# A change to a kernel

A Trainium2 kernel in Tile. Each change is traced through the code before it is run; then its result is given, and at the end why.

## The inputs

From the reference program:

~~~python
D_MODEL = 1024
BATCH = 1
SEQ = 512
DEPTH = 1
MEM_LEN = 256
MIX_WIDTH = D_MODEL
HGRN_WIDTH = MIX_WIDTH // 2
MLSTM_WIDTH = MIX_WIDTH - HGRN_WIDTH
HGRN_HEADS = 4
HGRN_HEAD_DIM = HGRN_WIDTH // HGRN_HEADS
MLSTM_HEADS = 4
MLSTM_HEAD_DIM = MLSTM_WIDTH // MLSTM_HEADS
CONV_WIDTH = 5
XATTN_HEADS = 4
XATTN_HEAD_DIM = D_MODEL // XATTN_HEADS
D_FF = 4 * D_MODEL
CHUNK = 64
NORM_EPS = 1e-6
MLSTM_FGATE_BIAS = 3.0
IN_SPLITS = (HGRN_WIDTH, HGRN_WIDTH, HGRN_WIDTH, HGRN_WIDTH, HGRN_WIDTH,
             MLSTM_WIDTH, MLSTM_WIDTH, MLSTM_WIDTH, MLSTM_WIDTH,
             MLSTM_HEADS, MLSTM_HEADS, MLSTM_HEADS, MLSTM_HEADS)
D_IN = 5 * HGRN_WIDTH + 4 * MLSTM_WIDTH + 4 * MLSTM_HEADS
kernel_name = "bidir_hgrn2_mlstm_hybrid_encoder"
_drawn_inputs = setup_inputs
def setup_inputs(seed: int = 0) -> dict:
    key = jax.random.key(seed)
    ks = jax.random.split(key, 20)
    def nrm(k, shape, scale):
        return jax.random.normal(k, shape, jnp.float32) * scale
    def gain(k, shape):
        return 1.0 + 0.05 * jax.random.normal(k, shape, jnp.float32)
    fgate_offset = jnp.concatenate([jnp.zeros((D_IN - 2 * MLSTM_HEADS,), jnp.float32),
                                    jnp.full((2 * MLSTM_HEADS,), MLSTM_FGATE_BIAS, jnp.float32)])
    return {
        "x": nrm(ks[0], (BATCH, SEQ, D_MODEL), 1.0),
        "mem": nrm(ks[1], (BATCH, MEM_LEN, D_MODEL), 1.0),
        "norm_mix": gain(ks[2], (DEPTH, D_MODEL)),
        "norm_xattn": gain(ks[3], (DEPTH, D_MODEL)),
        "norm_mem": gain(ks[4], (DEPTH, D_MODEL)),
        "norm_mlp": gain(ks[5], (DEPTH, D_MODEL)),
        "norm_final": gain(ks[6], (D_MODEL,)),
        "w_in": nrm(ks[7], (DEPTH, D_MODEL, D_IN), D_MODEL ** -0.5),
        "b_in": nrm(ks[8], (DEPTH, D_IN), 0.02) + fgate_offset,
        "hgrn_lb_logits": nrm(ks[9], (2, DEPTH, HGRN_WIDTH), 0.5),
        "hgrn_norm": gain(ks[10], (DEPTH, HGRN_WIDTH)),
        "mlstm_conv_w": nrm(ks[11], (DEPTH, CONV_WIDTH, 2 * MLSTM_WIDTH), CONV_WIDTH ** -0.5),
        "mlstm_conv_b": nrm(ks[12], (DEPTH, 2 * MLSTM_WIDTH), 0.02),
        "mlstm_norm": gain(ks[13], (DEPTH, MLSTM_WIDTH)),
        "w_out": nrm(ks[14], (DEPTH, MIX_WIDTH, D_MODEL), MIX_WIDTH ** -0.5),
        "w_xq": nrm(ks[15], (DEPTH, D_MODEL, D_MODEL), D_MODEL ** -0.5),
        "w_xkv": nrm(ks[16], (DEPTH, D_MODEL, 2 * D_MODEL), D_MODEL ** -0.5),
        "w_xo": nrm(ks[17], (DEPTH, D_MODEL, D_MODEL), D_MODEL ** -0.5),
        "w_up": nrm(ks[18], (DEPTH, D_MODEL, D_FF), D_MODEL ** -0.5),
        "w_down": nrm(ks[19], (DEPTH, D_FF, D_MODEL), D_FF ** -0.5),
    }
def setup_inputs(seed=0):
    import zlib
    import numpy as np
    out = dict(_drawn_inputs(seed))
    spreads = {}
    factors = {'norm_xattn': 8.0,
     'norm_mem': 8.0,
     'hgrn_norm': 2.713,
     'mlstm_conv_b': 8.0,
     'mlstm_norm': 3.136,
     'norm_mlp': 6.197}
    for name, (base, spread) in spreads.items():
        noise = np.random.default_rng([zlib.crc32(name.encode()), seed]).standard_normal(out[name].shape)
        drawn = base * np.exp(spread * noise) if base else spread * noise
        out[name] = __import__('jax').numpy.asarray(drawn.astype(out[name].dtype))
    for name, factor in factors.items():
        out[name] = (out[name] * factor).astype(out[name].dtype)
    return out
~~~

## The kernel

This version passes the check below.

~~~python
from contextlib import ExitStack
from itertools import chain
import numpy as np
import concourse.bass as bass
import concourse.tile as tile
from concourse import mybir
from concourse._compat import with_exitstack
F32 = mybir.dt.float32
F32R = mybir.dt.float32r
U8 = mybir.dt.uint8
AF = mybir.ActivationFunctionType
ALU = mybir.AluOpType
AX = mybir.AxisListType
PSUM = bass.MemoryType.PSUM
P = 128
S = 512
D = 1024
M = 256
KT = D // P
NT = S // P
NH = 4
EPS = 1e-6
NEG = -1.0e30
KSCALE = float(128 ** -0.5)
XSCALE = float(256 ** -0.5)
V_XATTN, V_MEM, V_MLP = 0, 8, 16
V_Q, V_FF, V_FB, V_G = 24, 28, 32, 36
V_MQK, V_MO, V_GATE = 40, 48, 52
V_HN, V_MN = 53, 57
V_CW, V_CB, V_LB = 61, 101, 109
NV = 117
C_ID, C_MF, C_MB, C_SEL, NC1 = 0, 128, 256, 384, 392
C_INC, C_SUF, C_ISUF, C_PRE, C_ONE = 0, 128, 256, 384, 512
NC_ = NC1 + 640
LEVELS = (1, 2, 4, 8, 16, 32, 64)
def _split_order():
    def d(m, c0, n):
        return [("d", m, 0, c0 + P * i) for i in range(n)]
    def t(m, k0, c0, n=4):
        return [("t", m, k0 + 2 * i, c0) for i in range(n)]
    seq = t("in", 0, 1536) + [("d", "gate", 0, 0)]
    for g in (0, 512, 1024, 2048):
        seq += d("in", g, 2)
    for g in (0, 512, 1024):
        seq += d("in", g + 256, 2)
    seq += d("in", 2560, 2) + d("in", 3072, 2) + d("in", 2304, 2)
    seq += t("in", 0, 3584) + d("in", 4096, 2) + d("in", 4352, 2)
    seq += d("in", 2816, 2) + d("in", 3328, 2)
    seq += d("kv", 0, 8) + t("kv", 0, 1024) + t("kv", 0, 1536)
    seq += t("out", 0, 0) + t("out", 0, 512)
    seq += d("xq", 0, 8)
    seq += t("xo", 0, 0) + t("xo", 0, 512)
    for f in range(4):
        for j in range(4):
            seq += d("up", 1024 * f + P * j, 1) + d("up", 1024 * f + P * (j + 4), 1)
        for g in range(2):
            seq += [("t", "down", 8 * f + 2 * g + k, c) for k in (0, 4) for c in (0, 512)]
    return seq
SEQ = _split_order()
SIDX = {key: i for i, key in enumerate(SEQ)}
@with_exitstack
def trunk(ctx: ExitStack, tc: tile.TileContext, x, mem, wpk, vec, cst, lmask, rmask, rows, out):
    nc = tc.nc
    big = ctx.enter_context(tc.tile_pool(name="big", bufs=1))
    sb = ctx.enter_context(tc.tile_pool(name="sb", bufs=1))
    psm = ctx.enter_context(tc.tile_pool(name="psm", bufs=4, space=PSUM))
    pss = ctx.enter_context(tc.tile_pool(name="pss", bufs=4, space=PSUM))
    v, sc, gp, pe = nc.vector, nc.scalar, nc.gpsimd, nc.tensor
    cnt = [0]
    def nm(s):
        cnt[0] += 1
        return f"{s}_{cnt[0]}"
    def T(tag, w, bufs, dt=F32):
        return (sb if w == 516 else big).tile([P, w], dt, tag=tag, name=nm(tag), bufs=bufs)
    def mmb():
        return psm.tile([P, 512], F32, tag="mm", name=nm("mm"))
    def smb():
        return pss.tile([P, 512], F32, tag="sm", name=nm("sm"))
    def tiny(w):
        return sb.tile([P, w], F32, tag=f"tiny{w}", name=nm("tiny"), bufs=2 if w == 8 else 6)
    def ap(t, off, *dims):
        a = t[:, :]
        return bass.AP(a.tensor, a.offset + off, [list(a.ap[0])] + [list(d) for d in dims])
    A16 = lambda: T("as", 2560, 2)
    A4 = lambda dt=F32: T("a4", 1024, 10, dt)
    T2 = lambda: T("t2", 516, 5)
    G4 = lambda dt=F32: T("gate", 1024, 2, dt)
    RG = lambda: T("rg", 1024, 1)
    VV = lambda: T("vv", 516, 8)
    XT = lambda: [T("xT", 4096, 2, F32R) for _ in range(2)]
    YT1 = lambda dt=F32R: T("yT", 1024, 8, dt)
    hl = lambda t: (t[:, 0:512], t[:, 512:1024])
    cs = sb.tile([P, NC1], F32, name="cs")
    vc = sb.tile([P, NV], F32, name="vc")
    lm = sb.tile([P, len(LEVELS) * P], U8, name="lm")
    ident = cs[:, C_ID:C_ID + P]
    grow1 = RG()
    xin = [A16(), A16()]
    xtile = [xin[t // 2][:, (t % 2) * 1024:(t % 2) * 1024 + 1024] for t in range(4)]
    misc = sb.tile([P, 64], F32, name="misc")
    nh = misc[:, 0:1]
    nh0 = misc[:, 1:2]
    gp.memset(nh0, -0.5)
    sc.activation(nh, nh0, AF.Copy)
    def load_x(t):
        nc.sync.dma_start(out=xtile[t], in_=x[t * P:t * P + P, :])
    load_x(0)
    nc.scalar.dma_start(out=grow1[0:1, :], in_=rows[0:1, :])
    nc.scalar.dma_start(out=cs, in_=cst[:, 0:NC1])
    one1 = misc[0:1, 63:64]
    gp.memset(one1, 1.0)
    gmix = [mmb(), mmb()]
    for g in range(2):
        pe.matmul(gmix[g], lhsT=one1.to_broadcast([1, P]), rhs=grow1[0:1, g * 512:g * 512 + 512], start=True, stop=True)
    def small_setup():
        lmf = A4()
        nc.sync.dma_start(out=vc, in_=vec)
        nc.sync.dma_start(out=lmf[:, 0:len(LEVELS) * P], in_=lmask)
        v.tensor_copy(lm, lmf[:, 0:len(LEVELS) * P])
        le, lr = tiny(8), tiny(8)
        lg = vc[:, V_LB:V_LB + 8]
        v.tensor_tensor(out=le, in0=lg, in1=lg, op=ALU.subtract)
        sc.activation(le, le, AF.Exp)
        v.reciprocal(lr, le)
        v.tensor_tensor(out=le, in0=le, in1=lr, op=ALU.mult)
        v.tensor_tensor(out=lb[:, 0:8], in0=le, in1=le, op=ALU.subtract)
        v.tensor_scalar(out=lb[:, 8:16], in0=lb[:, 0:8], scalar1=-1.0, scalar2=1.0, op0=ALU.mult, op1=ALU.add)
        v.tensor_copy(selr, cs[:, C_SEL:C_SEL + 8])
        v.tensor_scalar(out=negb, in0=vc[:, V_FF:V_FF + 8], scalar1=-1.0, scalar2=None, op0=ALU.mult)
    selr = sb.tile([P, 8], F32R, name="selr")
    lb = misc[:, 10:26]
    negb = misc[:, 2:10]
    def rstd_of(ss, w, n):
        ms = tiny(w)
        v.tensor_scalar(out=ms, in0=ss, scalar1=1.0 / n, scalar2=EPS, op0=ALU.mult, op1=ALU.add)
        r = tiny(w)
        gp.tensor_tensor(out=r, in0=ms, in1=nh.to_broadcast([P, w]), op=ALU.pow)
        return r, ms
    chains = []
    turn = [0]
    rate = [1]
    def tick():
        for _ in range(rate[0]):
            tick1()
    def tick1():
        if chains:
            turn[0] += 1
            g = chains[turn[0] % min(2, len(chains))]
            try:
                next(g)
            except StopIteration:
                chains.remove(g)
    def drain():
        while chains:
            tick()
    st_tiles, hl_tiles = {}, {}
    def load(i):
        if i >= len(SEQ) or i in st_tiles or SEQ[i][1] == "down":
            return
        t = T("st", 1024, 3)
        nc.sync.dma_start(out=t, in_=wpk[i])
        st_tiles[i] = t
    def split(i):
        if i >= len(SEQ) or i in hl_tiles or SEQ[i][1] == "down":
            return
        load(i)
        s = st_tiles[i]
        hi, lo = T("wh", 1024, 3, F32R), T("wl", 1024, 3, F32R)
        split_out(hi, lo, s)
        hl_tiles[i] = (hi, lo)
    def weights(key):
        i = SIDX[key]
        with (tc.high_priority() if i > 2 else ExitStack()):
            for n in range(i, i + 3):
                split(n)
            load(i + 3)
        return hl_tiles[i]
    def split_out(dst_hi, dst_lo, src):
        sc.activation(dst_hi, src, AF.Copy)
        v.tensor_tensor(out=dst_lo, in0=src, in1=dst_hi.bitcast(F32), op=ALU.subtract)
    def mm3(ps, ah, al, bh, bl, first, last):
        pe.matmul(ps, lhsT=ah, rhs=bh, start=first, stop=False)
        pe.matmul(ps, lhsT=ah, rhs=bl, start=False, stop=False)
        pe.matmul(ps, lhsT=al, rhs=bh, start=False, stop=last)
    def xk(tiles, n=512):
        o = []
        for k in range(8):
            t = tiles[k // 4]
            b = (k % 4) * 2 * n
            o.append((t[:, b:b + n], t[:, b + n:b + 2 * n]))
        return o
    def proj_d(mat, c0, xs, n=512, count=2):
        for j in range(count):
            wh, wl = weights(("d", mat, 0, c0 + P * j))
            ps = mmb()
            for k in range(8):
                z = slice(k * P, k * P + P)
                mm3(ps[:, :n], wh[:, z], wl[:, z], xs[k][0], xs[k][1], k == 0, k == 7)
                if k == 3:
                    tick()
            yield ps
            tick()
    def proj_t(mat, k0, c0, xs, ntile=4, pre=None, late=False):
        acc = [mmb() for _ in range(ntile)]
        def part(t, q, w):
            for k in range(2):
                kk = 2 * q + k
                xh, xl = xs[kk][0][:, t * P:t * P + P], xs[kk][1][:, t * P:t * P + P]
                z = slice(k * 512, k * 512 + 512)
                mm3(acc[t], xh, xl, w[0][:, z], w[1][:, z], kk == 0, kk == 7)
        for q in range(2 if late else 3):
            w = weights(("t", mat, k0 + 2 * q, c0))
            for t in range(ntile):
                part(t, q, w)
                if t % 2 == 1:
                    tick()
        if pre is not None:
            pre()
        tail = [(q, weights(("t", mat, k0 + 2 * q, c0))) for q in range(2 if late else 3, 4)]
        for t in range(ntile):
            for q, w in tail:
                part(t, q, w)
            yield t, acc[t]
            if t % 2 == 1:
                tick()
    xT = XT()
    load(0)
    load_x(1)
    load_x(2)
    load(1)
    load_x(3)
    junk = G4()
    for t in range(4):
        xt = xtile[t]
        ss = tiny(1)
        sc.activation(junk, xt, AF.Square, accum_out=ss)
        r, _ = rstd_of(ss, 1, D)
        with tc.high_priority():
            for g in range(2):
                xg = xt[:, g * 512:g * 512 + 512]
                v.scalar_tensor_tensor(out=xg, in0=xg, scalar=r, in1=gmix[g], op0=ALU.mult, op1=ALU.mult)
                ps = smb()
                for k in range(4):
                    pe.transpose(ps[:, k * P:k * P + P], xg[:, k * P:k * P + P], ident)
                p3 = ps[:, :].rearrange("p (k t) -> p k t", t=P)
                split_out(ap(xT[g], t * P, [1024, 4], [1, P]), ap(xT[g], 512 + t * P, [1024, 4], [1, P]), p3)
        if t < 2:
            split(t)
    small_setup()
    xs = xk(xT)
    vh = []
    def bias_row(i):
        b = T2()
        nc.sync.dma_start(out=b[:, 0:512], in_=rows[1 + i // 2:2 + i // 2, (i % 2) * 512:(i % 2) * 512 + 512].to_broadcast([P, 512]))
        return b
    bvh = bias_row(0)
    for t, ps in proj_t("in", 0, 1536, xs):
        d = VV()
        v.tensor_tensor(out=d[:, 0:512], in0=ps, in1=bvh[:, 0:512], op=ALU.add)
        vh.append(d)
    ys = [None] * 8
    def hgrn_evac(p, which, psums, st):
        for j, ps in psums:
            h = 2 * p + j
            if which == 0:
                sg = T2()
                bq = vc[:, V_Q + h:V_Q + h + 1]
                sc.activation(sg[:, 0:512], ps, AF.Sigmoid, bias=bq)
                qt = T2()
                v.scalar_tensor_tensor(out=qt[:, 0:512], in0=ps, scalar=bq, in1=sg[:, 0:512], op0=ALU.add, op1=ALU.mult)
                st[h] = {"q": qt}
            else:
                dr = which - 1
                s_ = st[h]
                if dr == 0:
                    s_["f"], s_["k"] = A4(), A4()
                z = slice(dr * 512, dr * 512 + 512)
                c = dr * 4 + h
                sg = s_["f"][:, z]
                sc.activation(sg, ps, AF.Sigmoid, bias=vc[:, V_FF + c:V_FF + c + 1])
                kk = s_["k"][:, z]
                sc.activation(kk, ps, AF.Sigmoid, bias=negb[:, c:c + 1], scale=-1.0)
                oml, lbc = lb[:, 8 + c:9 + c], lb[:, c:c + 1]
                v.tensor_scalar(out=sg, in0=sg, scalar1=oml, scalar2=lbc, op0=ALU.mult, op1=ALU.add)
                v.tensor_scalar(out=kk, in0=kk, scalar1=oml, scalar2=None, op0=ALU.mult)
    def hgrn_chain(h, s_):
        q, f, k = s_["q"], s_["f"], s_["k"]
        q2 = A4()
        v.tensor_tensor(out=q2[:, 0:512], in0=q[:, 0:512], in1=f[:, 512:1024], op=ALU.mult)
        v.tensor_tensor(out=q2[:, 512:1024], in0=q[:, 0:512], in1=f[:, 0:512], op=ALU.mult)
        A = A16()
        Adiag = ap(A, 0, [512 + P, 4], [1, P])
        kc = T2()
        v.tensor_tensor(out=kc[:, 0:512], in0=k[:, 0:512], in1=k[:, 512:1024], op=ALU.add)
        yield
        ps = smb()
        for w in range(4):
            z = slice(w * P, w * P + P)
            pe.matmul(ps[:, z], lhsT=kc[:, z], rhs=q[:, z], start=True, stop=True)
        sc.activation(Adiag, ps[:, :].rearrange("p (w t) -> p w t", t=P), AF.Copy)
        def kcomb(L):
            t = T2()
            sc.activation(t[:, 0:512].rearrange("p (b e j) -> p b e j", e=2, j=L),
                          ap(k, 0, [2 * L, 512 // (2 * L)], [512 + L, 2], [1, L]), AF.Copy)
            return t
        kc = kcomb(1)
        yield
        for li, L in enumerate(LEVELS):
            ps = smb()
            for w in range(4):
                z = slice(w * P, w * P + P)
                pe.matmul(ps[:, z], lhsT=kc[:, z],
                          rhs=ap(q2, w * P, [2 * L, P // (2 * L)], [512 + L, 2], [1, L]), start=True, stop=True)
            update(q2, k, f, L)
            if L < 64:
                kc = kcomb(2 * L)
            v.copy_predicated(Adiag, lm[:, li * P:li * P + P].unsqueeze(1).to_broadcast([P, 4, P]),
                              ps[:, :].rearrange("p (w t) -> p w t", t=P))
            yield
        ps = smb()
        for b in range(2):
            w0, w1 = slice(b * 256, b * 256 + P), slice(b * 256 + P, b * 256 + 256)
            pe.matmul(ps[:, b * 256 + P:b * 256 + 256], lhsT=k[:, w0], rhs=q2[:, 512 + b * 256 + P:512 + b * 256 + 256], start=True, stop=True)
            pe.matmul(ps[:, b * 256:b * 256 + P], lhsT=k[:, 512 + b * 256 + P:512 + b * 256 + 256], rhs=q2[:, w0], start=True, stop=True)
        sc.activation(ap(A, P, [1024 + 256, 2], [1, P]), ap(ps, P, [256, 2], [1, P]), AF.Copy)
        sc.activation(ap(A, 512, [1024 + 256, 2], [1, P]), ap(ps, 0, [256, 2], [1, P]), AF.Copy)
        update(q2, k, f, 128)
        yield
        for dr in range(2):
            ps = smb()
            for i in range(2):
                if dr == 0:
                    pe.matmul(ps[:, i * 256:i * 256 + 256], lhsT=k[:, i * P:i * P + P], rhs=q2[:, 768:1024], start=True, stop=True)
                else:
                    pe.matmul(ps[:, i * 256:i * 256 + 256], lhsT=k[:, 768 + i * P:768 + i * P + P], rhs=q2[:, 0:256], start=True, stop=True)
            dst = ap(A, 256, [512, 2], [1, 256]) if dr == 0 else ap(A, 1024, [512, 2], [1, 256])
            sc.activation(dst, ps[:, :].rearrange("p (i t) -> p i t", t=256), AF.Copy)
        yield
        ps = smb()
        for t in range(4):
            for s in range(4):
                pe.matmul(ps[:, t * P:t * P + P], lhsT=A[:, s * 512 + t * P:s * 512 + t * P + P],
                          rhs=vh[s][:, h * P:h * P + P], start=(s == 0), stop=(s == 3))
        o = T2()
        sc.activation(o[:, 0:512], ps, AF.Copy)
        yield
        yield from head_out(o, s_["gate"], V_HN + h, h)
    def update(q2, k, f, L):
        nb = 512 // (2 * L)
        if L == 128:
            qa, ta = ap(q2, 0, [896, 2], [1, P]), ap(f, 640, [-384, 2], [0, P])
            v.tensor_tensor(out=qa, in0=qa, in1=ta, op=ALU.mult)
            ka, tb = ap(k, 0, [896, 2], [1, P]), ap(f, 128, [640, 2], [0, P])
            v.tensor_tensor(out=ka, in0=ka, in1=tb, op=ALU.mult)
            return
        qa = ap(q2, 0, [512 + L, 2], [2 * L, nb], [1, L])
        ta = ap(f, 512 + L, [-(512 + L), 2], [2 * L, nb], [0, L])
        v.tensor_tensor(out=qa, in0=qa, in1=ta, op=ALU.mult)
        ka = ap(k, 0, [512 + L, 2], [2 * L, nb], [1, L])
        tb = ap(f, L, [512 - L, 2], [2 * L, nb], [0, L])
        v.tensor_tensor(out=ka, in0=ka, in1=tb, op=ALU.mult)
        if L < 128:
            fa = ap(f, 0, [512, 2], [2 * L, nb])
            fb = ap(f, L, [512, 2], [2 * L, nb])
            v.tensor_tensor(out=fa, in0=fa, in1=fb, op=ALU.mult)
    def head_out(o, gate, gcol, idx):
        junk = T2()
        ss = tiny(4)
        for t in range(4):
            z = slice(t * P, t * P + P)
            sc.activation(junk[:, z], o[:, z], AF.Square, accum_out=ss[:, t:t + 1])
        r, _ = rstd_of(ss, 4, P)
        v.tensor_tensor(out=o[:, 0:512].rearrange("p (t e) -> p t e", e=P),
                        in0=o[:, 0:512].rearrange("p (t e) -> p t e", e=P),
                        in1=r.unsqueeze(2).to_broadcast([P, 4, P]), op=ALU.mult)
        yield
        ps = smb()
        for t in range(4):
            z = slice(t * P, t * P + P)
            pe.transpose(ps[:, z], o[:, z], ident)
        v.scalar_tensor_tensor(out=gate, in0=ps, scalar=vc[:, gcol:gcol + 1], in1=gate, op0=ALU.mult, op1=ALU.mult)
        ys[idx] = hl(YT1())
        split_out(ys[idx][0], ys[idx][1], gate)
        yield
    ml = {}
    def gates_proj():
        gh, gl = weights(("d", "gate", 0, 0))
        ps = mmb()
        for k in range(8):
            z = slice(k * P, k * P + P)
            mm3(ps, gh[:, z], gl[:, z], xs[k][0], xs[k][1], k == 0, k == 7)
        grow = A4()
        sc.activation(grow[:, 0:512], ps, AF.Identity, bias=vc[:, V_GATE:V_GATE + 1])
        ml["grow"] = grow
    def gates_chain():
        grow = ml["grow"]
        ps = smb()
        for t in range(4):
            pe.transpose(ps[:, t * P:t * P + P], grow[:, t * P:t * P + P], ident)
        gt = sb.tile([P, 64], F32, name="gt")
        v.tensor_copy(gt[:, :].rearrange("p (w g h) -> p w g h", g=4, h=4), ap(ps, 0, [P, 4], [32, 4], [1, 4]))
        ig = ap(gt, 0, [16, 4], [1, 8])
        z = ap(gt, 8, [16, 4], [1, 8])
        w3 = lambda t: t[:, :].rearrange("p (w c) -> p w c", c=8)
        az, u, s, s2, pl = tiny(32), tiny(32), tiny(32), tiny(32), tiny(32)
        v.scalar_tensor_tensor(out=w3(az), in0=z, scalar=-1.0, in1=z, op0=ALU.mult, op1=ALU.min)
        sc.activation(u, az, AF.Exp)
        v.tensor_scalar(out=s, in0=u, scalar1=2.0, scalar2=None, op0=ALU.add)
        v.reciprocal(s, s)
        v.tensor_tensor(out=s, in0=s, in1=u, op=ALU.mult)
        v.tensor_tensor(out=s2, in0=s, in1=s, op=ALU.mult)
        v.tensor_scalar(out=pl, in0=s2, scalar1=1.0 / 17, scalar2=1.0 / 15, op0=ALU.mult, op1=ALU.add)
        for n in (13, 11, 9, 7, 5, 3, 1):
            v.tensor_tensor(out=pl, in0=pl, in1=s2, op=ALU.mult)
            v.tensor_scalar(out=pl, in0=pl, scalar1=1.0 / n, scalar2=None, op0=ALU.add)
        v.scalar_tensor_tensor(out=pl, in0=pl, scalar=-2.0, in1=s, op0=ALU.mult, op1=ALU.mult)
        lf = tiny(32)
        v.scalar_tensor_tensor(out=w3(lf), in0=z, scalar=0.0, in1=w3(pl), op0=ALU.min, op1=ALU.add)
        for _ in range(4):
            yield
        tri = A4()
        nc.sync.dma_start(out=tri[:, 0:640], in_=cst[:, NC1:NC_])
        pb = smb()
        for i, c in enumerate((C_INC, C_SUF, C_ISUF, C_PRE, C_ONE)):
            pe.matmul(pb[:, i * 32:i * 32 + 32], lhsT=tri[:, c:c + P], rhs=lf, start=True, stop=True)
        bd = sb.tile([P, 128], F32, name="bd")
        b4 = lambda g, w, dr: bd[:, g * 32 + w * 8 + dr * 4:g * 32 + w * 8 + dr * 4 + 4]
        bg = lambda g, dr: ap(bd, g * 32 + dr * 4, [8, 4], [1, 4])
        pg = lambda i, dr: ap(pb, i * 32 + dr * 4, [8, 4], [1, 4])
        igd = lambda dr: ap(gt, dr * 4, [16, 4], [1, 4])
        for dr in range(2):
            v.tensor_tensor(out=bg(0, dr), in0=igd(dr), in1=pg(2 * dr, dr), op=ALU.subtract)
            v.tensor_tensor(out=bg(1, dr), in0=igd(dr), in1=pg(2 * dr + 1, dr), op=ALU.add)
        tot = lambda w, dr: pb[:, 128 + w * 8 + dr * 4:128 + w * 8 + dr * 4 + 4]
        gp.memset(bd[:, 64:128], 0.0)
        for w in (0, 1):
            v.tensor_tensor(out=b4(2, w, 0), in0=b4(1, w, 0), in1=tot(w + 1, 0), op=ALU.add)
            v.tensor_tensor(out=b4(2, 3 - w, 1), in0=b4(1, 3 - w, 1), in1=tot(2 - w, 1), op=ALU.add)
        v.tensor_tensor(out=b4(3, 0, 0), in0=b4(2, 0, 0), in1=tot(2, 0), op=ALU.add)
        v.tensor_tensor(out=b4(3, 3, 1), in0=b4(2, 3, 1), in1=tot(1, 1), op=ALU.add)
        ml["bd"] = lambda g, w, dr, h: bd[:, g * 32 + w * 8 + dr * 4 + h:g * 32 + w * 8 + dr * 4 + h + 1]
        yield
        lp = A4()
        gp.memset(lp[:, 0:512], 0.0)
        for dr in range(2):
            v.tensor_copy(ap(lp, dr * 32, [P, 4], [1, 4]), ap(lf, dr * 4, [8, 4], [1, 4]))
        ps = smb()
        for t in range(4):
            pe.transpose(ps[:, t * P:t * P + P], lp[:, t * P:t * P + P], ident)
        lrow = grow[:, 512:1024]
        sc.activation(lrow[0:64, 0:512], ps[0:64, :], AF.Copy)
        rm = lp[:, 512:1024]
        nc.sync.dma_start(out=rm[0:64, 0:512], in_=rmask)
        yield
        fm = A4()
        Fr, mr = fm[:, 0:512], fm[:, 512:1024]
        gp.memset(Fr[0:64, 0:512], 0.0)
        gp.memset(mr[0:64, 0:512], 0.0)
        def rows_ap(t, dr):
            a = t[0:4, 0:512] if dr == 0 else t[32:36, 0:512]
            if dr == 0:
                return a
            return bass.AP(a.tensor, a.offset + 511, [list(a.ap[0]), [-1, 512]])
        for dr in range(2):
            v.tensor_tensor_scan(out=rows_ap(mr, dr), data0=rows_ap(lrow, dr), data1=rows_ap(grow, dr),
                                 initial=0.0, op0=ALU.add, op1=ALU.max)
            v.tensor_tensor_scan(out=rows_ap(Fr, dr), data0=rows_ap(rm, dr), data1=rows_ap(lrow, dr),
                                 initial=0.0, op0=ALU.mult, op1=ALU.add)
        yield
        v.tensor_tensor(out=Fr[0:64, 0:512], in0=Fr[0:64, 0:512], in1=mr[0:64, 0:512], op=ALU.subtract)
        ar = big.tile([64, 1024], F32R, name="ar")
        split_out(ar[:, 0:512], ar[:, 512:1024], Fr[0:64, 0:512])
        ml["ar"] = ar
        ps = smb()
        for t in range(4):
            pe.transpose(ps[:, t * 64:t * 64 + 64], mr[0:64, t * P:t * P + P], ident[0:64, 0:64])
        em = sb.tile([P, 32], F32, name="em")
        sc.activation(em[:, :].rearrange("p (w g h) -> p w g h", g=2, h=4), ap(ps, 0, [64, 4], [32, 2], [1, 4]), AF.Exp, scale=-1.0)
        ml["em"] = em
        yield
    mv = []
    def mv_proj():
        b = bias_row(1)
        for t, ps in proj_t("in", 0, 3584, xs):
            d = VV()
            gp.memset(ap(d, P, [129, 4], [1, 1]), 1.0)
            v.tensor_tensor(out=ap(d, 0, [129, 4], [1, P]), in0=ps[:, :].rearrange("p (h e) -> p h e", e=P),
                            in1=b[:, 0:512].rearrange("p (h e) -> p h e", e=P), op=ALU.add)
            mv.append(d)
    mq = {}
    def conv_evac(h, isk, ps):
        c = (4 if isk else 0) + h
        pad = T2()
        gp.memset(pad[:, 0:2], 0.0)
        gp.memset(pad[:, 514:516], 0.0)
        sc.activation(pad[:, 2:514], ps, AF.Identity, bias=vc[:, V_MQK + c:V_MQK + c + 1])
        acc = T2()
        a = acc[:, 0:512]
        cw = lambda j: vc[:, V_CW + j * 8 + c:V_CW + j * 8 + c + 1]
        v.tensor_scalar(out=a, in0=pad[:, 0:512], scalar1=cw(0), scalar2=vc[:, V_CB + c:V_CB + c + 1], op0=ALU.mult, op1=ALU.add)
        for j in range(1, 5):
            v.scalar_tensor_tensor(out=a, in0=pad[:, j:j + 512], scalar=cw(j), in1=a, op0=ALU.mult, op1=ALU.add)
        sg = pad[:, 0:512]
        sc.activation(sg, a, AF.Sigmoid)
        if not isk:
            mq[h] = YT1(F32)
        v.scalar_tensor_tensor(out=mq[h][:, isk * 512:isk * 512 + 512], in0=a, scalar=KSCALE if isk else 1.0,
                               in1=sg, op0=ALU.mult, op1=ALU.mult)
    def mlstm_chain(h, gate):
        q, k = mq[h][:, 0:512], mq[h][:, 512:1024]
        St = A16()
        bcol, ar, em = ml["bd"], ml["ar"], ml["em"]
        for dr in range(2):
            pa = smb()
            lw = selr[0:64, dr * 4 + h:dr * 4 + h + 1].to_broadcast([64, P])
            pe.matmul(pa, lhsT=lw, rhs=ar[:, 0:512], start=True, stop=False)
            pe.matmul(pa, lhsT=lw, rhs=ar[:, 512:1024], start=False, stop=True)
            am = T2()
            cm = cs[:, C_MF + dr * P:C_MF + dr * P + P]
            v.tensor_tensor(out=am[:, 0:512].rearrange("p (w t) -> p w t", t=P), in0=pa[:, :].rearrange("p (w t) -> p w t", t=P),
                            in1=cm.unsqueeze(1).to_broadcast([P, 4, P]), op=ALU.add)
            for ws in range(4):
                for wt in (range(ws, 4) if dr == 0 else range(0, ws + 1)):
                    gap = abs(wt - ws)
                    col = ws * 640 + ((wt - ws) * P if dr == 0 else (4 - ws) * P + wt * P)
                    src = (am if gap == 0 else pa)[:, wt * P:wt * P + P]
                    sc.activation(St[:, col:col + P], src, AF.Exp, bias=bcol(gap, ws, dr, h))
            yield
        for ws in range(4):
            ps = smb()
            pe.matmul(ps, lhsT=k[:, ws * P:ws * P + P], rhs=q, start=True, stop=True)
            nf = 512 - ws * P
            a = St[:, ws * 640:ws * 640 + nf]
            v.tensor_tensor(out=a, in0=a, in1=ps[:, ws * P:512], op=ALU.mult)
            a = St[:, ws * 640 + nf:ws * 640 + 640]
            v.tensor_tensor(out=a, in0=a, in1=ps[:, 0:(ws + 1) * P], op=ALU.mult)
            if ws % 2 == 1:
                yield
        ho = T2()
        for wt in range(4):
            ps = smb()
            for dr in range(2):
                wss = list(range(0, wt + 1)) if dr == 0 else list(range(wt, 4))
                for i, ws in enumerate(wss):
                    col = ws * 640 + ((wt - ws) * P if dr == 0 else (4 - ws) * P + wt * P)
                    pe.matmul(ps[:, dr * 129:dr * 129 + 129], lhsT=St[:, col:col + P], rhs=mv[ws][:, h * 129:h * 129 + 129],
                              start=(i == 0), stop=(i == len(wss) - 1))
            den = ap(ps, P, [129, 2], [1, 1])
            e2 = ap(em, wt * 8 + h, [4, 2], [1, 1])
            nd = tiny(2)
            n3 = nd[:, :].unsqueeze(2)
            v.tensor_scalar(out=n3, in0=den, scalar1=-1.0, scalar2=None, op0=ALU.mult)
            v.tensor_tensor(out=n3, in0=n3, in1=den, op=ALU.max)
            v.tensor_tensor(out=n3, in0=n3, in1=e2, op=ALU.max)
            rd = tiny(2)
            v.reciprocal(rd, nd)
            z = slice(wt * P, wt * P + P)
            sc.activation(ho[:, z], ps[:, 0:P], AF.Copy, scale=rd[:, 0:1])
            v.scalar_tensor_tensor(out=ho[:, z], in0=ps[:, 129:257], scalar=rd[:, 1:2], in1=ho[:, z], op0=ALU.mult, op1=ALU.add)
            if wt % 2 == 1:
                yield
        yield from head_out(ho, gate, V_MN + h, 4 + h)
    hst = {}
    def hgrn_proj(p):
        for which, g in enumerate((0, 512, 1024)):
            for j, ps in enumerate(proj_d("in", g + 256 * p, xs)):
                hgrn_evac(p, which, [(j, ps)], hst)
    def gate_proj(c0, bcol, silu, buf=G4):
        gt = buf()
        for j, ps in enumerate(proj_d("in", c0, xs)):
            g = gt[:, j * 512:j * 512 + 512]
            b = vc[:, bcol + j:bcol + j + 1]
            sc.activation(g, ps, AF.Sigmoid, bias=b)
            if silu:
                v.scalar_tensor_tensor(out=g, in0=ps, scalar=b, in1=g, op0=ALU.add, op1=ALU.mult)
        return gt
    def qk_proj(p):
        for isk in range(2):
            for j, ps in enumerate(proj_d("in", 2560 + 512 * isk + 256 * p, xs)):
                conv_evac(2 * p + j, isk, ps)
                yield
    def hgrn_gate(p):
        gt = gate_proj(2048 + 256 * p, V_G + 2 * p, True)
        for j in range(2):
            hst[2 * p + j]["gate"] = gt[:, j * 512:j * 512 + 512]
    def hgrn_start(p):
        for j in range(2):
            chains.append(hgrn_chain(2 * p + j, hst[2 * p + j]))
    def mlstm_start(p, gt):
        for j in range(2):
            chains.append(mlstm_chain(2 * p + j, gt[:, j * 512:j * 512 + 512]))
    gates_proj()
    chains.append(gates_chain())
    hgrn_proj(0)
    drain()
    hgrn_start(0)
    hgrn_gate(0)
    hgrn_proj(1)
    list(qk_proj(0))
    hgrn_gate(1)
    drain()
    hgrn_start(1)
    for _ in range(4):
        tick()
    rate[0] = 2
    mv_proj()
    rate[0] = 1
    mo0 = gate_proj(4096, V_MO, False, RG)
    mo1 = gate_proj(4352, V_MO + 2, False)
    mt = [A4(), A4()]
    for t in range(2):
        a = mt[t]
        nc.sync.dma_start(out=a, in_=mem[t * P:t * P + P, :])
        s2_ = tiny(2)
        for c in range(2):
            jk = smb()
            sc.activation(jk, a[:, c * 512:c * 512 + 512], AF.Square, accum_out=s2_[:, c:c + 1])
        ss = tiny(1)
        v.tensor_tensor(out=ss, in0=s2_[:, 0:1], in1=s2_[:, 1:2], op=ALU.add)
        r, _ = rstd_of(ss, 1, D)
        v.tensor_scalar(out=a, in0=a, scalar1=r, scalar2=None, op0=ALU.mult)
    drain()
    mlstm_start(0, mo0)
    memT = [A4(F32R) for _ in range(4)]
    ms = [(memT[k // 2][:, (k % 2) * 512:(k % 2) * 512 + 256], memT[k // 2][:, (k % 2) * 512 + 256:(k % 2) * 512 + 512])
          for k in range(8)]
    for k in range(8):
        ps = smb()
        for t in range(2):
            pe.transpose(ps[:, t * P:t * P + P], mt[t][:, k * P:k * P + P], ident)
        g = vc[:, V_MEM + k:V_MEM + k + 1]
        hi, lo = ms[k]
        sc.activation(hi, ps[:, 0:256], AF.Copy, scale=g)
        v.scalar_tensor_tensor(out=lo, in0=ps[:, 0:256], scalar=g, in1=hi.bitcast(F32), op0=ALU.mult, op1=ALU.subtract)
    list(qk_proj(1))
    mlstm_start(1, mo1)
    kT = [A4(F32R) for _ in range(4)]
    for i in range(4):
        for j, ps in enumerate(proj_d("kv", 256 * i, ms, 256)):
            split_out(kT[i][:, j * 512:j * 512 + 256], kT[i][:, j * 512 + 256:j * 512 + 512], ps[:, :256])
    mvx = {}
    for c in range(2):
        for t, ps in proj_t("kv", 0, 1024 + 512 * c, ms, 2):
            d = A4(F32R)
            split_out(d[:, 0:512], d[:, 512:1024], ps)
            mvx[t, c] = d
    drain()
    xr = {}
    for c in range(2):
        for t in range(4):
            xr[t, c] = VV()[:, 0:512]
            nc.sync.dma_start(out=xr[t, c], in_=x[t * P:t * P + P, c * 512:c * 512 + 512])
    def stats(ssum, t, c):
        junk = T2()
        sc.activation(junk[:, 0:512], xr[t, c], AF.Square, accum_out=ssum[:, 2 * t + c:2 * t + c + 1])
    def proj_res(mat, k0, src, tgt, st, pre=None):
        for c in range(2):
            for t, ps in proj_t(mat, k0, 512 * c, src, pre=pre if c == 0 else None):
                v.tensor_tensor(out=xr[t, c], in0=ps, in1=xr[t, c], op=ALU.add)
                stats(st, t, c)
                transp(tgt, t, c)
    def transp(tgt, t, c):
        dst, gcol = tgt
        ps = smb()
        for k in range(4):
            pe.transpose(ps[:, k * P:k * P + P], xr[t, c][:, k * P:k * P + P], ident)
        for k in range(4):
            g = vc[:, gcol + 4 * c + k:gcol + 4 * c + k + 1]
            hi = dst[c][:, k * 1024 + t * P:k * 1024 + t * P + P]
            lo = dst[c][:, k * 1024 + 512 + t * P:k * 1024 + 512 + t * P + P]
            sc.activation(hi, ps[:, k * P:k * P + P], AF.Copy, scale=g)
            v.scalar_tensor_tensor(out=lo, in0=ps[:, k * P:k * P + P], scalar=g, in1=hi.bitcast(F32), op0=ALU.mult, op1=ALU.subtract)
    def rstd_tok(st, n=1.0):
        s4 = tiny(4)
        v.tensor_tensor(out=s4[:, :].unsqueeze(2), in0=ap(st, 0, [2, 4], [1, 1]), in1=ap(st, 1, [2, 4], [1, 1]), op=ALU.add)
        ms_ = tiny(4)
        v.tensor_scalar(out=ms_, in0=s4, scalar1=1.0 / D, scalar2=EPS, op0=ALU.mult, op1=ALU.add)
        return ms_
    st1 = misc[:, 26:34]
    x2T = XT()
    proj_res("out", 0, ys, (x2T, V_XATTN), st1)
    x2 = xk(x2T)
    ms1 = rstd_tok(st1)
    esc = misc[:, 50:58]
    gp.tensor_tensor(out=esc[:, 0:4], in0=ms1, in1=nh.to_broadcast([P, 4]), op=ALU.pow)
    v.tensor_scalar(out=esc[:, 0:4], in0=esc[:, 0:4], scalar1=XSCALE, scalar2=None, op0=ALU.mult)
    v.tensor_scalar(out=esc[:, 4:8], in0=esc[:, 0:4], scalar1=-1.0, scalar2=None, op0=ALU.mult)
    os_ = [None] * 8
    qd = {}
    def xattn_chain(h):
        sp = [smb(), smb()]
        for t in range(4):
            ps = sp[t // 2][:, (t % 2) * 256:(t % 2) * 256 + 256]
            for j in range(2):
                qh, ql = qd[h][j][:, t * P:t * P + P], qd[h][j][:, 512 + t * P:512 + t * P + P]
                kh, kl = kT[h][:, j * 512:j * 512 + 256], kT[h][:, j * 512 + 256:j * 512 + 512]
                mm3(ps, qh, ql, kh, kl, j == 0, j == 1)
        mx, sm, rs = tiny(4), tiny(4), tiny(4)
        prs = []
        for u in range(2):
            v.tensor_reduce(out=mx[:, 2 * u:2 * u + 2], in_=sp[u][:, :].rearrange("p (t k) -> p t k", k=256), op=ALU.max, axis=AX.X)
            v.tensor_tensor(out=mx[:, 2 * u:2 * u + 2], in0=mx[:, 2 * u:2 * u + 2], in1=esc[:, 4 + 2 * u:6 + 2 * u], op=ALU.mult)
            pr = T2()
            for i in range(2):
                t = 2 * u + i
                sc.activation(pr[:, i * 256:i * 256 + 256], sp[u][:, i * 256:i * 256 + 256], AF.Exp, bias=mx[:, t:t + 1],
                              scale=esc[:, t:t + 1], accum_out=sm[:, t:t + 1])
            v.reciprocal(rs[:, 2 * u:2 * u + 2], sm[:, 2 * u:2 * u + 2])
            for i in range(2):
                z = pr[:, i * 256:i * 256 + 256]
                v.tensor_scalar(out=z, in0=z, scalar1=rs[:, 2 * u + i:2 * u + i + 1], scalar2=None, op0=ALU.mult)
            prs.append(pr)
        yield
        pp = [smb(), smb()]
        for t in range(4):
            for j in range(2):
                c = (t % 2) * 256 + j * P
                pe.transpose(pp[j][:, t * P:t * P + P], prs[t // 2][:, c:c + P], ident)
        pT = T("as", 2560, 2, F32R)
        for j in range(2):
            split_out(pT[:, j * 1024:j * 1024 + 512], pT[:, j * 1024 + 512:j * 1024 + 1024], pp[j])
        yield
        for j in range(2):
            ps = mmb() if h < 2 else smb()
            for kt in range(2):
                vt = mvx[kt, h // 2]
                e0 = (h % 2) * 256 + j * P
                mm3(ps, vt[:, e0:e0 + P], vt[:, 512 + e0:512 + e0 + P], pT[:, kt * 1024:kt * 1024 + 512],
                    pT[:, kt * 1024 + 512:kt * 1024 + 1024], kt == 0, kt == 1)
            d = YT1()
            split_out(d[:, 0:512], d[:, 512:1024], ps)
            os_[2 * h + j] = hl(d)
    for h in range(4):
        qd[h] = []
        for ps in proj_d("xq", 256 * h, x2):
            d = YT1()
            split_out(d[:, 0:512], d[:, 512:1024], ps)
            qd[h].append(d)
        chains.append(xattn_chain(h))
    st2 = misc[:, 34:42]
    x3T = XT()
    proj_res("xo", 0, os_, (x3T, V_MLP), st2, drain)
    x3 = xk(x3T)
    ms2 = rstd_tok(st2)
    r4 = tiny(4)
    gp.tensor_tensor(out=r4, in0=ms2, in1=nh.to_broadcast([P, 4]), op=ALU.pow)
    rrow = RG()
    def rms_row():
        ps = smb()
        for t in range(4):
            pe.transpose(ps[:, t * P:t * P + P], r4[:, t:t + 1].to_broadcast([P, P]), ident)
        sc.activation(rrow[:, 0:512], ps, AF.Copy)
    ORDER = ("P1", "P2", "P6", "P5", "P7", "P3", "P4")
    JOBS = [("P1", 0), ("P2", 0), ("P1", 1), ("P2", 1)] + [(p, g) for p in ORDER[2:] for g in range(2)]
    raw, jobs_hl = {}, {}
    def raw_load(f, n):
        if n == 0 or n == 2:
            t = A16()
            raw[f, n], raw[f, n + 1] = t[:, 0:1024], t[:, 1024:2048]
        elif n >= 4:
            raw[f, n] = (G4() if n < 6 else A4())[:, :]
        g, kc = divmod(n, 4)
        i = SIDX["t", "down", 8 * f + 2 * g + 4 * (kc // 2), 512 * (kc % 2)]
        nc.sync.dma_start(out=raw[f, n], in_=wpk[i])
    def source(f, p, g):
        b11, b12, b21, b22 = [raw[f, 4 * g + n] for n in range(4)]
        sub = lambda o, a, b: v.tensor_tensor(out=o, in0=a, in1=b, op=ALU.subtract)
        if p == "P1":
            return b11
        if p == "P2":
            return b21
        if p == "P3":
            return b22
        if p == "P5":
            sub(b11, b22, raw[f, g, "T2"])
            return b11
        if p == "P6":
            return raw[f, g, "T2"]
        if p == "P7":
            return b12
        sub(b21, b21, raw[f, g, "T2"])
        return b21
    def early_sums(f, g):
        b11, b12, b21, b22 = [raw[f, 4 * g + n] for n in range(4)]
        v.tensor_tensor(out=b12, in0=b22, in1=b12, op=ALU.subtract)
        t2 = raw[f, g, "T2"] = A4()[:, :]
        v.tensor_tensor(out=t2, in0=b12, in1=b11, op=ALU.add)
    def job(f, n):
        if n >= len(JOBS):
            if f < 3:
                split(SIDX["d", "up", 0, 1024 * (f + 1)] + n - len(JOBS))
            return None
        if (f, n) not in jobs_hl:
            s_ = source(f, *JOBS[n])
            hi, lo = T("wh", 1024, 3, F32R), T("wl", 1024, 3, F32R)
            split_out(hi, lo, s_)
            jobs_hl[f, n] = (hi, lo)
        return jobs_hl[f, n]
    def finish(t, r, first):
        o = 1 - first
        sc.activation(xr[t, first], xr[t, first], AF.Copy, scale=r)
        (nc.scalar if t == 3 else nc.sync).dma_start(out=out[t * P:t * P + P, first * 512:first * 512 + 512], in_=xr[t, first])
        z = xr[t, o]
        v.scalar_tensor_tensor(out=z, in0=z, scalar=r, in1=gfin[:, o * 512:o * 512 + 512], op0=ALU.mult, op1=ALU.mult)
        nc.sync.dma_start(out=out[t * P:t * P + P, o * 512:o * 512 + 512], in_=z)
    st3 = misc[:, 42:50]
    pieces = {}
    def add_to(t, c, ps, fin=False):
        z = xr[t, c]
        v.tensor_tensor(out=z, in0=ps, in1=z, op=ALU.add)
        if not fin:
            return
        stats(st3, t, c)
        if t not in pieces:
            pieces[t] = c
            v.tensor_tensor(out=z, in0=z, in1=gfin[:, c * 512:c * 512 + 512], op=ALU.mult)
            return
        s1 = tiny(1)
        v.tensor_tensor(out=s1, in0=st3[:, 2 * t:2 * t + 1], in1=st3[:, 2 * t + 1:2 * t + 2], op=ALU.add)
        r, _ = rstd_of(s1, 1, D)
        finish(t, r, pieces[t])
    for f in range(4):
        sta = []
        for p in range(4):
            a = []
            for j in range(2):
                ps, = proj_d("up", 1024 * f + P * (p + 4 * j), x3, count=1)
                for n in ((0, 1), (2, 3), (4,), (5,), (6,), (7,), (), ())[2 * p + j]:
                    raw_load(f, n)
                if p == 3 and j == 1:
                    with tc.high_priority():
                        job(f, 0)
                        job(f, 1)
                if f == 0 and p == 0 and j == 0:
                    rms_row()
                y = T2()[:, 0:512]
                v.scalar_tensor_tensor(out=y, in0=ps, scalar=0.0, in1=rrow[:, 0:512], op0=ALU.max, op1=ALU.mult)
                sc.activation(y, y, AF.Square)
                a.append(y)
            if p % 2 == 0:
                a11 = A4(F32R)
            o = (p % 2) * 512
            e = {}
            h, l = a11[:, o:o + 256], a11[:, o + 256:o + 512]
            split_out(h, l, a[0][:, 0:256])
            e["P1"] = (h, l)
            kb = A4(F32R)
            split_out(kb[:, 0:512], kb[:, 512:1024], a[1])
            e["P2"], e["P4"] = [(kb[:, u:u + 256], kb[:, 512 + u:768 + u]) for u in (0, 256)]
            sa, sb_ = T2()[:, 0:512], T2()[:, 0:512]
            s1, s2, s3, s4 = sa[:, 0:256], sa[:, 256:512], sb_[:, 0:256], sb_[:, 256:512]
            x1, x2_, x3_, x4 = a[0][:, 0:256], a[0][:, 256:512], a[1][:, 0:256], a[1][:, 256:512]
            v.tensor_tensor(out=s1, in0=x2_, in1=x4, op=ALU.add)
            v.tensor_tensor(out=s2, in0=s1, in1=x1, op=ALU.subtract)
            v.tensor_tensor(out=s3, in0=x1, in1=x2_, op=ALU.subtract)
            v.tensor_tensor(out=s4, in0=x3_, in1=s2, op=ALU.subtract)
            ya, yb = YT1(), YT1()
            split_out(ya[:, 0:512], ya[:, 512:1024], sa)
            split_out(yb[:, 0:512], yb[:, 512:1024], sb_)
            e["P5"], e["P6"] = [(ya[:, u:u + 256], ya[:, 512 + u:768 + u]) for u in (0, 256)]
            e["P7"], e["P3"] = [(yb[:, u:u + 256], yb[:, 512 + u:768 + u]) for u in (0, 256)]
            sta.append(e)
            if p % 2 == 1:
                early_sums(f, p // 2)
        fin = f == 3
        if fin:
            gfin = RG()
            nc.sync.dma_start(out=gfin, in_=rows[3:4, :].to_broadcast([P, D]))
        X, Y, Z = [smb(), smb()], [mmb(), mmb()], [smb(), smb()]
        bank = {"P1": X, "P2": Y, "P5": Z, "P6": X, "P3": Z, "P7": X, "P4": X}
        into = {"P1": [(0, 0)], "P2": [(0, 0)], "P5": [(2, 1)], "P6": [(0, 1)], "P3": [(0, 1)], "P7": [(2, 1)], "P4": [(2, 0)]}
        last = {"P2", "P3", "P7", "P4"}
        def product(p, g, u, w, first, end):
            for k in range(2):
                ah, al = [t[:, u * P:u * P + P] for t in sta[2 * g + k][p]]
                bh, bl = [t[:, k * 512:k * 512 + 512] for t in w]
                new = first and k == 0 and p in ("P1", "P2", "P5")
                fl = dict(skip_group_check=True)
                ps = bank[p][u]
                pe.matmul(ps, lhsT=ah, rhs=bh, start=new, stop=False, **fl)
                pe.matmul(ps, lhsT=ah, rhs=bl, start=False, stop=False, **fl)
                pe.matmul(ps, lhsT=al, rhs=bh, start=False, stop=end and k == 1, **fl)
        def ahead(n):
            with tc.high_priority():
                for m in range(n, n + 3):
                    job(f, m)
            return job(f, n)
        n = 0
        while n < len(JOBS):
            p, g = JOBS[n]
            if p == "P4":
                ws = [ahead(n), ahead(n + 1)]
                for u in range(2):
                    for g in range(2):
                        product(p, g, u, ws[g], False, g == 1)
                    add_to(2 + u, 0, bank[p][u], fin)
                n += 2
                continue
            w = ahead(n)
            for u in range(2):
                product(p, g, u, w, g == 0, g == 1)
                if g == 1:
                    for t0, c in into[p]:
                        add_to(t0 + u, c, bank[p][u], fin and p in last)
            n += 1
def _consts():
    i = np.arange(P)
    tau, s = i[:, None], i[None, :]
    c = np.zeros((P, NC_), np.float32)
    c[:, C_ID:C_ID + P] = tau == s
    c[:, NC1 + C_INC:NC1 + C_INC + P] = tau <= s
    c[:, NC1 + C_SUF:NC1 + C_SUF + P] = tau > s
    c[:, NC1 + C_ISUF:NC1 + C_ISUF + P] = tau >= s
    c[:, NC1 + C_PRE:NC1 + C_PRE + P] = tau < s
    c[:, NC1 + C_ONE:NC1 + C_ONE + P] = 1.0
    c[:, C_MF:C_MF + P] = np.where(tau <= s, 0.0, NEG)
    c[:, C_MB:C_MB + P] = np.where(tau >= s, 0.0, NEG)
    for j in range(8):
        c[j if j < 4 else 28 + j, C_SEL + j] = 1.0
    lmask = np.zeros((P, len(LEVELS) * P), np.float32)
    for n, L in enumerate(LEVELS):
        lmask[:, n * P:n * P + P] = (tau // (2 * L) == s // (2 * L)) & (tau // L != s // L)
    rmask = np.ones((64, S), np.float32)
    rmask[:32, 0::P] = 0.0
    rmask[32:, P - 1::P] = 0.0
    return c, lmask, rmask
def kernel(**inputs):
    import concourse.bacc as _bacc
    from concourse.bass_utils import run_bass_kernel_spmd as _run
    g = {k: np.asarray(a) for k, a in inputs.items()}
    f32 = np.float32
    x, mem = g["x"][0], g["mem"][0]
    mats = {"in": g["w_in"][0], "kv": g["w_xkv"][0], "out": g["w_out"][0], "xq": g["w_xq"][0],
            "xo": g["w_xo"][0], "up": g["w_up"][0], "down": g["w_down"][0]}
    b_in = g["b_in"][0]
    wg = np.zeros((D, P), f32)
    gb = np.zeros((P,), f32)
    for n in range(4):
        wg[:, 32 * n:32 * n + 4] = mats["in"][:, 4608 + 4 * n:4612 + 4 * n]
        gb[32 * n:32 * n + 4] = b_in[4608 + 4 * n:4612 + 4 * n]
    mats["gate"] = wg
    wpk = np.empty((len(SEQ), P, 1024), f32)
    for i, (kind, m, k0, c0) in enumerate(SEQ):
        W = mats[m]
        if kind == "d":
            wpk[i] = W[:, c0:c0 + P].reshape(8, P, P).transpose(1, 0, 2).reshape(P, 1024)
        else:
            wpk[i] = W[k0 * P:k0 * P + 256, c0:c0 + 512].reshape(2, P, 512).transpose(1, 0, 2).reshape(P, 1024)
    vec = np.zeros((P, NV), f32)
    def put(c, a):
        a = np.asarray(a).reshape(-1, P)
        vec[:, c:c + a.shape[0]] = a.T
    put(V_XATTN, g["norm_xattn"][0])
    put(V_MEM, g["norm_mem"][0])
    put(V_MLP, g["norm_mlp"][0])
    put(V_Q, b_in[0:512])
    put(V_FF, b_in[512:1024])
    put(V_FB, b_in[1024:1536])
    put(V_G, b_in[2048:2560])
    put(V_MQK, b_in[2560:3584])
    put(V_MO, b_in[4096:4608])
    put(V_GATE, gb)
    put(V_HN, g["hgrn_norm"][0])
    put(V_MN, g["mlstm_norm"][0])
    for j in range(5):
        put(V_CW + 8 * j, g["mlstm_conv_w"][0, j])
    put(V_CB, g["mlstm_conv_b"][0])
    put(V_LB, g["hgrn_lb_logits"][:, 0])
    cst, lmask, rmask = _consts()
    rows = np.zeros((4, D), f32)
    rows[0] = g["norm_mix"][0]
    rows[1, 0:512] = b_in[1536:2048]
    rows[1, 512:1024] = b_in[3584:4096]
    rows[3] = g["norm_final"]
    nc = _bacc.Bacc("TRN2", target_bir_lowering=False, num_devices=1)
    arrays, args = {}, []
    for name, a in (("x", x), ("mem", mem), ("wpk", wpk), ("vec", vec), ("cst", cst),
                    ("lmask", lmask), ("rmask", rmask), ("rows", rows)):
        a = np.ascontiguousarray(a)
        arrays[f"in_{name}"] = a
        args.append(nc.dram_tensor(f"in_{name}", a.shape, mybir.dt.from_np(a.dtype), kind="ExternalInput").ap())
    o = nc.dram_tensor("out_0", (S, D), F32, kind="ExternalOutput").ap()
    with tile.TileContext(nc) as tc:
        trunk(tc, *args, o)
    r = _run(nc, [arrays], core_ids=[0])
    return np.asarray(r.results[0]["out_0"]).reshape(1, S, D)
~~~

## The check

Each version is built for the chip and then run in the instruction-level simulator with its race detector on. The run must end, and the outputs must be finite and agree with the reference within bounds. A version can fail by a data race, a semaphore race, a deadlock, NaN or inf, wrong values, a read of memory that it has not written, or a refusal by the build. The simulator fills memory that was never written with NaN and refuses most reads of bytes that still belong to an earlier tile. Tile gives a tile its slot at its first write; tiles of one tag take their slots in the order in which the code first writes them, while other ready work may be reordered; a deadlock over slots is found when the kernel is built.

## Change 1, to the kernel above

~~~diff
--- before.py
+++ after.py
@@ -289,15 +289,19 @@
         v.tensor_tensor(out=q2[:, 0:512], in0=q[:, 0:512], in1=f[:, 512:1024], op=ALU.mult)
         v.tensor_tensor(out=q2[:, 512:1024], in0=q[:, 0:512], in1=f[:, 0:512], op=ALU.mult)
         A = A16()
-        Adiag = ap(A, 0, [512 + P, 4], [1, P])
+        def half(t, step, j, i):
+            a = t[64 * j:64 * j + 64, :]
+            return bass.AP(a.tensor, a.offset + 64 * i, [list(a.ap[0]), [step, 4], [1, 64]])
         kc = T2()
         v.tensor_tensor(out=kc[:, 0:512], in0=k[:, 0:512], in1=k[:, 512:1024], op=ALU.add)
         yield
         ps = smb()
         for w in range(4):
-            z = slice(w * P, w * P + P)
-            pe.matmul(ps[:, z], lhsT=kc[:, z], rhs=q[:, z], start=True, stop=True)
-        sc.activation(Adiag, ps[:, :].rearrange("p (w t) -> p w t", t=P), AF.Copy)
+            for j in range(2):
+                z = slice(w * P + 64 * j, w * P + 64 * j + 64)
+                pe.matmul(ps[64 * j:64 * j + 64, z], lhsT=kc[:, z], rhs=q[:, z], start=True, stop=True)
+        for j in range(2):
+            sc.activation(half(A, 512 + P, j, j), half(ps, P, j, j), AF.Copy)
         def kcomb(L):
             t = T2()
             sc.activation(t[:, 0:512].rearrange("p (b e j) -> p b e j", e=2, j=L),
@@ -308,14 +312,24 @@
         for li, L in enumerate(LEVELS):
             ps = smb()
             for w in range(4):
-                z = slice(w * P, w * P + P)
-                pe.matmul(ps[:, z], lhsT=kc[:, z],
-                          rhs=ap(q2, w * P, [2 * L, P // (2 * L)], [512 + L, 2], [1, L]), start=True, stop=True)
+                for j in range(2):
+                    ks = kc[:, w * P + 64 * j:w * P + 64 * j + 64]
+                    if L == 64:
+                        i = 1 - j
+                        rhs = q2[:, w * P + i * 576:w * P + i * 576 + 64]
+                    else:
+                        i = j
+                        rhs = ap(q2, w * P + 64 * i, [2 * L, 64 // (2 * L)], [512 + L, 2], [1, L])
+                    pe.matmul(ps[64 * j:64 * j + 64, w * P + 64 * i:w * P + 64 * i + 64], lhsT=ks, rhs=rhs, start=True, stop=True)
             update(q2, k, f, L)
             if L < 64:
                 kc = kcomb(2 * L)
-            v.copy_predicated(Adiag, lm[:, li * P:li * P + P].unsqueeze(1).to_broadcast([P, 4, P]),
-                              ps[:, :].rearrange("p (w t) -> p w t", t=P))
+            for j in range(2):
+                if L == 64:
+                    sc.activation(half(A, 512 + P, j, 1 - j), half(ps, P, j, 1 - j), AF.Copy)
+                else:
+                    v.copy_predicated(half(A, 512 + P, j, j), lm[64 * j:64 * j + 64, li * P + 64 * j:li * P + 64 * j + 64].unsqueeze(1).to_broadcast([64, 4, 64]),
+                                      half(ps, P, j, j))
             yield
         ps = smb()
         for b in range(2):
~~~

### Trace

1. The diff, hunk by hunk.
- Hunk 1: `Adiag` is replaced by `half(t, step, j, i)`. The first product becomes eight 64×64 matmuls into one `smb()` tile (pool `pss`, tag "sm"), copied into `A` (tag "as", 2560 wide) by two activations.
- Hunk 2: each level runs eight 64×64 matmuls, with a new `rhs` for L<64 and for L=64. The evacuation is two `copy_predicated` on halves with a slice of `lm`, or two Copy activations at L=64.
- No tile, tag, `bufs` value, `yield` or semaphore is added or removed.

2. What `half` addresses. `a = t[64*j:64*j+64, :]` takes 64 partitions from 64j through dim 0. The offset gains `64*i` elements, then come `[step, 4], [1, 64]`.
- On `A`, step 640: columns w·640+64i to +63. The largest is 1920+64+63 = 2047, inside 2560.
- On `ps`, step 128: the largest is 384+64+63 = 511, inside 512.
- Both later steps are shorter than a row, so no dim moves to another partition. Window w of `A` starts at w·640 = w·512 + w·128, the block s = t = w of the final read `A[:, s*512 + t*P : ...]`.

3. First product. For w=0, j=0: `z`=0:64, out `ps[0:64, 0:64]`. For w=0, j=1: `z`=64:128, out `ps[64:128, 64:128]`. For w=3, j=1: `z`=448:512, out `ps[64:128, 448:512]`.
The old matmul gave element (a, b) = sum over channels of kc[c, w·128+a]·q[c, w·128+b]. The new one gives that value for a and b in the same half, at the same partition and column. `half(ps, P, j, j)` reads partitions 64j.., columns w·128+64j..+63, exactly what was written. No unwritten PSUM byte is read.

4. Are these matmuls legal? `lhsT` is [128, 64] and `rhs` is [128, 64], both fp32, starting at partition 0. The output has 64 partitions from 0 or 64. The Trainium skill, "TensorE: Matmul & The Clock Gate", states that the row position comes from the operands' start partition and the column position from the output's, at 0/32/64/96. Here the positions are (0,0) and (0,64), both allowed.

5. Can two of them collide in the bank? All eight use rows 0–127, so they differ only in column tile. The Trainium skill, "PSUM — Partial Sum Buffer", says different column tiles may share a bank on disjoint partitions, and that the danger lies with different row tiles. j=0 writes quadrants 0–1 and j=1 writes quadrants 2–3. Every matmul has `start=True, stop=True`, so each clears written-bits only, overwrites its own columns, and nothing accumulates afterwards. Earlier blocks keep their data.

6. Levels L<64, the `rhs`. The old pattern was offset w·128, `[2L, 128/(2L)], [512+L, 2], [1, L]`. Output column b·2L + e·L + jj reads q2[w·128 + b·2L + e·(512+L) + jj]. Output column 64 begins at b = 64/(2L), at offset w·128+64, which is the new offset `w*P + 64*i`.
- L=1: count 32, 32·2·1 = 64 columns.
- L=8: count 4, 4·2·8 = 64 columns.
- L=32: count 1, 1·2·32 = 64 columns. For w=3, i=1 it reads 448..479, then 448+544 = 992..1023, the last column of `q2`.
`ks` is the matching half of `kc`, fully written by `kcomb`. Values and bounds agree with the old product on the diagonal halves.

7. Does any L<64 mask select an off-diagonal half, which is no longer computed? The mask is `(tau // (2*L) == s // (2*L)) & (tau // L != s // L)`. With 2L ≤ 64 dividing 64, equal `tau // (2L)` puts both indices in one half. Nothing is lost. The slice `lm[64j:64j+64, li*P+64j : +64]` is that diagonal part; for li=5, j=1 it covers columns 704..767 of 896. Broadcast, it is [64, 4, 64], the shape of both `half` operands. Mask, destination and source all start at partition 64j, so the SBUF operands share a quadrant, and only one input lies in PSUM.

8. Level L=64. The mask has tau//128 == s//128 always, and tau//64 != s//64: all ones on the off-diagonal halves, zero elsewhere. A plain copy of those halves is the same operation.
The old `rhs` was `[128,1],[576,2],[1,64]` from w·128, so output half i reads w·128 + i·576, as in `q2[:, w*P + i*576 : +64]`.
- w=0, j=0, i=1: `rhs` 576:640, out `ps[0:64, 64:128]`.
- w=0, j=1, i=0: `rhs` 0:64, out `ps[64:128, 0:64]`.
- w=3, j=0, i=1: `rhs` 960:1024, out `ps[0:64, 448:512]`.
`half(ps, P, j, 1-j)` reads these blocks and no other.

9. Is `A` complete before the final matmuls read it? The old first copy filled each 128×128 diagonal block at once. Now the halves (j, j) are written by the first two activations and the halves (j, 1−j) by the L=64 activations. The only access in between is `copy_predicated`, confined to (j, j), already written. The off-diagonal 128-blocks come from unchanged code: offsets 128 and 1408, 512 and 1792, then 256/768 and 1024/1536 at width 256. With diagonal blocks at 0, 640, 1280 and 1920, all sixteen blocks of 0..2047 are written on all 128 partitions.

10. Ordering. The matmuls of a level are traced before `update(q2, k, f, L)`, so Tile records the update as a write after their read of `q2`. `kc = kcomb(2*L)` is rebound after `ks` was taken. Each `ps` bank is written by TensorE and then read by a single engine: ScalarE for the first product and L=64, VectorE otherwise. Tile serializes same-bank pairs of two engines within a tile. The ScalarE writes to (j, 1−j) and the VectorE writes to (j, j) are disjoint column ranges on each partition.

11. Slots. The first write of `A` stays in the same segment, on ScalarE, after the first product. The sequence of `smb()`, `T2()` and `A16()` calls is unchanged. At L=64 the release of `ps` now waits on two ScalarE copies, which need only that level's matmuls and the slot `A` already holds. The preceding `kcomb(64)` was traced one level earlier. No new slot wait and no cycle arise; SBUF use is equal.

12. Weighing. No step found a fault. The riskiest new access is the final read of the halves (j, 1−j) of `A`, no longer covered by the first copy. It is closed by `sc.activation(half(A, 512 + P, j, 1 - j), half(ps, P, j, 1 - j), AF.Copy)`. The remaining risk is a refusal of a 64-column fp32 matmul at output partition 64; the position rule of step 4 allows it. Every retained element is the same 128-term sum as before, so the version is expected to pass.

Verdict before the run: it passes the check (chance of passing: 88 in 100).

### Result

The version passed the check. It also gave the right result on a Trainium2 chip.

## Why change 1 passed

A near version read memory that it had not written, or went out of bounds:

~~~text
RuntimeError: Attempt to read data for psum tensor sm_133_787 (id: 31) accessed memory that's potentially conflicting with
  - sm_93_541 (line 78, id: 21)
~~~

From that version to this one:

~~~diff
--- before.py
+++ after.py
@@ -290,5 +290,7 @@
         v.tensor_tensor(out=q2[:, 512:1024], in0=q[:, 0:512], in1=f[:, 0:512], op=ALU.mult)
         A = A16()
-        Adiag = ap(A, 0, [512 + P, 4], [1, P])
+        def half(t, step, j, i):
+            a = t[64 * j:64 * j + 64, :]
+            return bass.AP(a.tensor, a.offset + 64 * i, [list(a.ap[0]), [step, 4], [1, 64]])
         kc = T2()
         v.tensor_tensor(out=kc[:, 0:512], in0=k[:, 0:512], in1=k[:, 512:1024], op=ALU.add)
@@ -296,7 +298,9 @@
         ps = smb()
         for w in range(4):
-            z = slice(w * P, w * P + P)
-            pe.matmul(ps[:, z], lhsT=kc[:, z], rhs=q[:, z], start=True, stop=True)
-        sc.activation(Adiag, ps[:, :].rearrange("p (w t) -> p w t", t=P), AF.Copy)
+            for j in range(2):
+                z = slice(w * P + 64 * j, w * P + 64 * j + 64)
+                pe.matmul(ps[64 * j:64 * j + 64, z], lhsT=kc[:, z], rhs=q[:, z], start=True, stop=True)
+        for j in range(2):
+            sc.activation(half(A, 512 + P, j, j), half(ps, P, j, j), AF.Copy)
         def kcomb(L):
             t = T2()
@@ -321,6 +325,10 @@
             if L < 64:
                 kc = kcomb(2 * L)
-            v.copy_predicated(Adiag, lm[:, li * P:li * P + P].unsqueeze(1).to_broadcast([P, 4, P]),
-                              ps[:, :].rearrange("p (w t) -> p w t", t=P))
+            for j in range(2):
+                if L == 64:
+                    sc.activation(half(A, 512 + P, j, 1 - j), half(ps, P, j, 1 - j), AF.Copy)
+                else:
+                    v.copy_predicated(half(A, 512 + P, j, j), lm[64 * j:64 * j + 64, li * P + 64 * j:li * P + 64 * j + 64].unsqueeze(1).to_broadcast([64, 4, 64]),
+                                      half(ps, P, j, j))
             yield
         ps = smb()
~~~

The easiest place to break was the read of each level's `ps`. The level matmuls write `ps[64 * j:64 * j + 64, w * P + 64 * i:w * P + 64 * i + 64]`: eight 64×64 blocks, half of the 128×512 tile. The deciding rule is the simulator's, shown in the message: most reads of bytes that still belong to an earlier tile are refused.

The passing version reads only written blocks: `half(ps, P, j, j)` for L<64, where `i = j`, and `half(ps, P, j, 1 - j)` at `L == 64`, where `i = 1 - j`. The mask in `_consts` selects nothing outside them.

The near version kept `v.copy_predicated(Adiag, ...)` with source `ps[:, :].rearrange("p (w t) -> p w t", t=P)`, the whole tile. The unwritten half still held an earlier "sm" tile, hence `sm_133_787` conflicting with `sm_93_541`. The message names no instruction; this copy, at L=1, is the likely reader. In the original kernel the same line was safe because four 128×128 matmuls filled `ps`.

The mask is zero on the stale blocks, so the near version would likely do no harm on a chip (not run). The passing version was right on the chip.

The trace in hindsight. The forecast was right. Steps 6 to 8 decided it: the `rhs` offsets (448, 992..1023, 960:1024), the mask slice 704..767 of 896 and the L=64 blocks all recount correctly. Step 9's sixteen blocks of `A` also hold.

Steps 3 and 8 state that the PSUM read matches the written blocks. For L<64, where the near version likely failed, steps 6 and 7 only imply it, and step 12 ranks the read of `A` as riskier. The build and the chip run settle step 12's doubt about a 64-column fp32 matmul with output at partition 64. No step rested on left-out lines.

To carry over. When matmuls are narrowed to sub-blocks of a PSUM tile, compare every reader's source pattern with the blocks written in each branch. A predicated copy over the whole tile still reads the unwritten part, even where its mask is zero.
